# A change to a kernel

A Trainium2 kernel in raw Bass. Each change is traced through the code before it is run; then its result is given, and at the end why.

## The inputs

From the reference program:

~~~python
D_MODEL = 1024
BATCH = 1
SEQ = 512
DEPTH = 2
CHUNK = 64
CONV_W = 4
BR_W = 512
N_BRANCH = 3
DN_HEADS = 4
DN_DK = 128
DN_DV = 128
LRU_W = BR_W
LRU_BLOCKS = 8
LRU_BLK = LRU_W // LRU_BLOCKS
LRU_C = 8.0
LA_HEADS = 8
LA_HD = 64
LA_PAST = 8
LA_BAND = (LA_PAST + 1) * CHUNK
REL_CLIP = 128
MEM_LEN = 256
XA_HEADS = 4
XA_HD = D_MODEL // XA_HEADS
D_FF = 2816
ALPHA = (2 * DEPTH) ** 0.25
BETA = (8 * DEPTH) ** -0.25
LN_EPS = 1e-5
NORM_EPS = 1e-6
NEG_INF = -1e30
SPLITS = (DN_HEADS * DN_DK, DN_HEADS * DN_DK, DN_HEADS * DN_DV, DN_HEADS * DN_DV,
          DN_HEADS, DN_HEADS, LRU_W, LRU_W, LA_HEADS * LA_HD, LA_HEADS * LA_HD,
          LA_HEADS * LA_HD, N_BRANCH * D_MODEL)
N_IN = sum(SPLITS)
kernel_name = "hybrid_deltanet_rglru_chunkattn_deepnorm"
~~~

The reference program's inputs, by name, type and shape:

~~~text
x: float32 [1, 512, 1024]
mem: float32 [1, 256, 1024]
ln_g: float32 [2, 4, 1024]
ln_b: float32 [2, 4, 1024]
ffn_w12: float32 [2, 2, 1024, 5632]
ffn_w3: float32 [2, 2, 2816, 1024]
mix_w_in: float32 [2, 1024, 7688]
dn_conv_w: float32 [2, 4, 1536]
dn_a_log: float32 [2, 4]
dn_dt_bias: float32 [2, 4]
dn_norm_w: float32 [2, 128]
lru_conv_w: float32 [2, 4, 512]
lru_conv_b: float32 [2, 512]
lru_gate_w: float32 [2, 2, 8, 64, 64]
lru_gate_b: float32 [2, 2, 512]
lru_lambda: float32 [2, 512]
la_rel_bias: float32 [2, 8, 257]
w_branch: float32 [2, 3, 512, 1024]
mix_w_out: float32 [2, 1024, 1024]
xa_wq: float32 [2, 1024, 1024]
xa_wkv: float32 [2, 1024, 2048]
xa_wo: float32 [2, 1024, 1024]
~~~

## The kernel

This version passes the check below. Parts that the changes do not touch are left out, as marked.

~~~python
from contextlib import ExitStack, contextmanager
import numpy as np
import concourse.bass as bass
from concourse import mybir
F32 = mybir.dt.float32
F32R = mybir.dt.float32r
ALU = mybir.AluOpType
ACT = mybir.ActivationFunctionType
AX = mybir.AxisListType
P = 128
DEPTH = 2
SEQ = 512
DM = 1024
KD = DM // P
FF = 2816
KF = FF // P
# ... lines 17 to 19 left out
HA = 8
HDA = 64
# ... lines 22 to 25 left out
CH = SEQ // P
REL = 128
ALPHA = (2 * DEPTH) ** 0.25
LN_EPS = 1e-5
# ... lines 30 to 36 stand in the diff
PHASES = [("ffn_up0", 2 * KF, 2 * KF), ("ffn_down0", KD, 3 * KD), ("att_qk", 2 * KB, 2 * KB),
          ("att_v", CH, CH), ("lru_x", KB, KB), ("lru_g", KB, KB), ("mixer", 16 * HN, 13 * HN), ("mix_out", KD, KD), ("mem_k", KD, KD), ("x_qa", 4, 4),
          ("mem_v", 4, KD), ("x_qb", 4, 4), ("x_out", KD, KD), ("ffn_up1", 2 * KF, 2 * KF), ("ffn_down1", KD, 3 * KD)]
TILE0, UNIT0 = {}, {}
# ... lines 41 to 44 left out
TILES, UNITS = _t, _u
def mixer_tiles():
    tiles, unit = [], 0
    def add(kind, a, b, at=0, ends=True):
        nonlocal unit
        tiles.append((kind, a, b, unit, at))
        unit += ends
# ... lines 52 to 97 left out
    at = DN_PE.index((h, step))
    return min(FILL_END, 4 * PARTS[0] + FILL_LRU + sum(parts_before(*x) for x in DN_PE[:at + 1]))
def parts_before(h, step):
    return FILL_AHEAD.get((h, step), FILL.get(step, 0) if (h, step) in CORE else 0)
OWNER = {"ffn_up0": "d", "ffn_down0": "d", "att_qk": "a", "att_v": "a", "lru_x": "a", "lru_g": "a", "mixer": "both",
         "mix_out": "d", "mem_k": "a", "x_qa": "a", "mem_v": "a", "x_qb": "a", "x_out": "d",
         "ffn_up1": "d", "ffn_down1": "d"}
FREE_D, FREE_A = {}, {}
_d = _a = 0
for _name, _tiles, _units in PHASES:
    FREE_D[_name], FREE_A[_name] = _d, _a
    _d += {"d": _tiles, "a": 0, "both": MIXER_D[-1]}[OWNER[_name]]
    _a += {"a": _tiles, "d": 0, "both": MIXER_A[-1]}[OWNER[_name]]
FREED_D, FREED_A = _d, _a
P_LNG, P_LNB = 0, 4 * KD
# ... lines 113 to 120 left out
PAR = P_DT + 1
# ... lines 122 to 126 left out
X_VALUES_OUT = 2
X_QUERY_OUT = {4: 0, 5: 1, 7: 2, 9: 3}
X_OUT_AHEAD = {11: [(0, 0)], 12: [(1, 0)], 13: [(0, 1)], 14: [(1, 1)], 15: [(0, 2), (1, 2)]}
# ... lines 130 to 147 stand in the diff
        return ins.then_inc(self.sem, 1)
class Chain:
    def __init__(self, eng, handle):
        self.eng, self.sem, self.base, self.n = eng, handle, 0, 0
    def link(self, ins):
        self.n += 1
        ins.then_inc(self.sem, 1)
        self.eng.wait_ge(self.sem, self.base + self.n)
# ... lines 156 to 163 left out
def delta_steps(ahead, beside, core, tail, end):
    steps = [x for s in range(LEVELS) for x in beside(s, 0, -1)] + ahead(0)
# ... lines 166 to 175 left out
    steps = only(h, "v_turned", "kq", "inv0_turned")
# ... lines 177 to 195 left out
    steps = only(h, "t0", "c1", "qk", "q_dec")
# ... lines 197 to 221 left out
def trunk(nc, xT, memT, stream, par_d, ba_w_d, gate_w_d, table_d, const_d, ext_d, outT):
    with ExitStack() as ctx:
        def sem(name):
            return ctx.enter_context(nc.semaphore(name))
        def sb(name, shape, dt=F32, scope=ctx):
            return scope.enter_context(nc.sbuf_tensor(name, shape, dt))
        xf = sb("xf", [P, KD, SEQ])
        xh = sb("xh", [P, KD, SEQ], F32R)
        xl = sb("xl", [P, KD, SEQ], F32R)
        raw = sb("raw", [P, SLOTS, UNIT])
        wh = sb("wh", [P, SLOTS, UNIT], F32R)
        wl = sb("wl", [P, SLOTS, UNIT], F32R)
        const = sb("const", [P, CONST])
        par = sb("par", [P, PAR])
        sb("par_fill", [P, 40])
        tmp = [sb(f"tmp{n}", [P, SEQ]) for n in range(4)]
        y_sum = sb("y_sum", [P, SEQ])
        sq_sum = sb("sq_sum", [P, SEQ])
        ones = sb("ones", [P, P])
        mean_w = sb("mean_w", [P, P])
        eps_rms = sb("eps_rms", [P, 1])
        eps_l2 = sb("eps_l2", [P, 1])
        eps_0 = sb("eps_0", [P, 1])
        stat = sb("stat", [P, 5, CH])
        rooted = sb("rooted", [P, 1])
        rms_w = sb("rms_w", [P, 1])
        with ExitStack() as ffn:
            hh = sb("hh", [P, KF, SEQ], F32R, ffn)
            hl = sb("hl", [P, KF, SEQ], F32R, ffn)
# ... lines 251 to 266 left out
                bias = sb("bias", [P, HA, 2 * P], F32, att)
# ... lines 268 to 297 left out
        with ExitStack() as xa:
# ... lines 299 to 303 left out
            oh = sb("oh", [P, KD, SEQ], F32R, xa)
            ol = sb("ol", [P, KD, SEQ], F32R, xa)
# ... lines 306 to 313 left out
        ident = const[:, C_ID:C_ID + P]
# ... lines 315 to 320 left out
        const_loaded, par_loaded = sem("const_loaded"), sem("par_loaded")
        mix_par_loaded = [sem(f"mix_par_loaded{n}") for n in range(3)]
        ext_stored, bias_loaded, mem_loaded, out_stored = sem("ext_stored"), sem("bias_loaded"), sem("mem_loaded"), sem("out_stored")
        unit_loaded = [sem(f"unit_loaded{s}") for s in range(SLOTS)]
        hi_step, unit_split, unit_begun = sem("hi_step"), sem("unit_split"), sem("unit_begun")
        consts_set, waited_apart = sem("consts_set"), sem("waited_apart")
        acc_ready = Signal(sem("acc_ready"), TILES)
        freed_d = Signal(sem("freed_d"), FREED_D, start=4)
        freed_a = Signal(sem("freed_a"), FREED_A, start=4)
# ... lines 330 to 342 stand in the diff
        scores = Signal(sem("scores"), HA * CH)
        biased, row_max = Signal(sem("biased"), HA * CH), Signal(sem("row_max"), HA * CH)
        exps, probs = Signal(sem("exps"), HA * CH), Signal(sem("probs"), HA * CH)
        turned, turned_out = Signal(sem("turned"), HA * CH), Signal(sem("turned_out"), HA * CH)
        att_out = Signal(sem("att_out"), HA, start=1)
        yc_hi, yc_lo = Signal(sem("yc_hi"), KB), Signal(sem("yc_lo"), KB)
        lru_act, lru_dve = StepSignal(sem("lru_act"), LRU_ACT), StepSignal(sem("lru_dve"), LRU_DVE)
        lru_gates = Signal(sem("lru_gates"), 2 * KB)
        lam_arg, lam_exp, lam_ready = (Signal(sem(n), 1) for n in ("lam_arg", "lam_exp", "lam_ready"))
# ... lines 352 to 354 left out
        dn_pe, dn_act, dn_dve = (StepSignal(sem(n), steps) for n, steps in (("dn_pe", DN_PE), ("dn_act", DN_ACT), ("dn_dve", DN_DVE)))
        partial = Signal(sem("partial"), KD)
        merged, merged_hi, merged_lo = (Signal(sem(n), KD) for n in ("merged", "merged_hi", "merged_lo"))
        mem_hi, mem_lo = Signal(sem("mem_hi"), 1), Signal(sem("mem_lo"), 1)
        x_scores, x_row_max, x_exps, x_probs, x_turned, x_turned_out = (
            Signal(sem(n), HX * CH) for n in ("x_scores", "x_row_max", "x_exps", "x_probs", "x_turned", "x_turned_out"))
        x_att_out = Signal(sem("x_att_out"), 2 * HX, start=1)
        xo_hi, xo_lo = (Signal(sem(n), 2 * HX) for n in ("xo_hi", "xo_lo"))
        dve_step, act_step = sem("dve_step"), sem("act_step")
# ... lines 364 to 369 stand in the diff
            bank = bank[:, :]
            return bank.rearrange("p (c m) -> p c m", c=CH)
# ... lines 372 to 374 left out
        ROUNDS = DEPTH * UNITS // SLOTS
        block = ctx.enter_context(nc.Block())
        @block.sync
        def _(sp):
            x_rows = xT.rearrange("(k p) t -> p k t", p=P)
            for s in range(SLOTS):
                sp.dma_start(raw[:, s, :], stream[s]).then_inc(unit_loaded[s], 16)
                if s < 2:
                    half = slice(s * KD // 2, (s + 1) * KD // 2)
                    sp.dma_start(xf[:, half, :], x_rows[:, half, :]).then_inc(x_loaded[s], 16)
            with sp.Fori(1, ROUNDS) as i:
                for s in range(SLOTS):
                    sp.wait_ge(unit_split, i * SLOTS + (s - SLOTS + 1))
# ... lines 388 to 394 stand in the diff
        def _(pool):
            pool.dma_start(const[:, :], const_d).then_inc(const_loaded, 16)
            pool.memset(ones[:, :], 1.0).then_inc(consts_set, 1)
            pool.memset(mean_w[:, :], 1.0 / DM).then_inc(consts_set, 1)
            pool.memset(eps_rms[:, :], NORM_EPS).then_inc(consts_set, 1)
            pool.memset(eps_l2[:, :], 4 * NORM_EPS).then_inc(consts_set, 1)
            pool.memset(eps_0[:, :], 0.0).then_inc(consts_set, 1)
            pool.memset(rms_w[:, :], 4.0 / P).then_inc(consts_set, 1)
            def split(i, s):
                pool.tensor_scalar(wh[:, s, :], raw[:, s, :], 1.0, 0.0, ALU.mult, ALU.add).then_inc(hi_step, 1)
                pool.wait_ge(hi_step, i * SLOTS + (s + 1))
                pool.tensor_tensor(wl[:, s, :], raw[:, s, :], wh[:, s, :].bitcast(F32), ALU.subtract).then_inc(unit_split, 1)
# ... lines 407 to 415 left out
        def _(pe):
            def mm(out, w, x, start=True, stop=True):
                return pe.matmul(out, w, x, start=start, stop=stop, skip_group_check=True)
            def three(out, w_hi, w_lo, x_hi_, x_lo_, start, stop, begins=False, low_ready=None):
                first = mm(out, w_hi, x_hi_, start, False)
                if begins:
                    first.then_inc(unit_begun, 1)
                mm(out, w_lo, x_hi_, False, False)
                if low_ready is not None:
                    low_ready()
                return mm(out, w_hi, x_lo_, False, stop)
            def unit_here(layer, u):
                pe.wait_ge(unit_split, layer * UNITS + (u + 1))
            def unit(out, s, k_tiles, at, rhs, start, stop, ready=None, begins=True):
                for n, k in enumerate(k_tiles):
                    low_ready = None if ready is None else ready(k)
                    c = slice((at + n) * P, (at + n + 1) * P)
                    last = three(out, wh[:, s, c], wl[:, s, c], *rhs(k), start and n == 0,
                                 stop and n == len(k_tiles) - 1, begins=begins and n == 0, low_ready=low_ready)
                return last
            def of_x(k):
                return xh[:, k, :], xl[:, k, :]
            def halves_ready(l, hi, lo, at):
                def ready(k):
                    pe.wait_ge(hi.sem, hi.at(l, at + k + 1))
                    return lambda: pe.wait_ge(lo.sem, lo.at(l, at + k + 1))
                return ready
            def free_bank(l, name, t):
                sig, base = (freed_d, FREE_D[name]) if OWNER[name] == "d" else (freed_a, FREE_A[name])
                pe.wait_ge(sig.sem, sig.at(l, base) + t)
            def simple_tile(l, name, n, ready=None, cols=slice(0, SEQ), rhs=of_x, i=0):
# ... lines 447 to 455 stand in the diff
                    for n in range(4):
                        mm(acc[:, n, :], wh[:, n, k * P:(k + 1) * P], xl[:, k, :], False, False)
                low_ready = {}
                for k in range(together):
                    low_ready[k] = ready(k)
                    c = slice(k * P, (k + 1) * P)
                    for n in range(4):
                        if k == 0:
                            unit_here(l, UNIT0[name] + n)
                        first = mm(acc[:, n, :], wh[:, n, c], xh[:, k, :], k == 0, False)
                        if k == 0 and n == 0:
                            first.then_inc(unit_begun, 1)
                        mm(acc[:, n, :], wl[:, n, c], xh[:, k, :], False, False)
                    if k:
                        low_row(k - 1)
                low_row(together - 1)
                for n in range(4):
                    unit(acc[:, n, :], n, range(together, KD), together, of_x, False, True,
# ... lines 474 to 480 stand in the diff
                groups.append([(3, k) for k in range(together)])
                low_ready, low_waited = {}, set()
                for at, group in enumerate(groups + [[]]):
                    for n, k in group:
                        if n == 0:
                            low_ready[k] = ready(k)
# ... lines 487 to 489 left out
                        first = mm(acc[:, n, :], wh[:, n, c], xh[:, k, :], k == 0, False)
# ... lines 491 to 498 left out
                for n in range(4):
                    unit(acc[:, n, :], n, range(together, KD), together, of_x, False, True,
                         ready if n == 0 else None, begins=n > 0).then_inc(acc_ready.sem, 1)
            def out_projection(l, name, norm, tile, beside=None):
                with pe.Fori(0, KD // 4) as i:
                    for n in range(4):
                        free_bank(l, name, i * 4 + (n - 3))
# ... lines 506 to 529 stand in the diff
                    return unit(acc[:, n, :], n, range(KD), 0, rhs, True, True, ready if n == 0 else None)
# ... lines 531 to 537 stand in the diff
                inner_ready = halves_ready(l, inner_hi, inner_lo, which * KF)
                def tile(i, n):
# ... lines 540 to 551 stand in the diff
                for t in range(CH):
                    free_bank(l, "att_v", t - 3)
                for n in range(4):
                    unit_here(l, UNIT0["att_v"] + n)
                    for t in range(CH):
                        for m in range(2):
# ... lines 558 to 560 left out
                            first = mm(o, xh[:, k, tok], wh[:, n, c], k == 0, False)
# ... lines 562 to 888 left out
            def cross_attention(l):
# ... lines 890 to 920 left out
                for n in range(HX * CH):
# ... lines 922 to 929 left out
                        values(n // CH)
                    for tile, head in X_OUT_AHEAD.get(n, ()):
# ... lines 932 to 938 stand in the diff
                        free_bank(l, "x_out", n - 3)
# ... lines 940 to 946 stand in the diff
            pe.wait_ge(const_loaded, 16)
            with pe.Fori(0, DEPTH) as l:
# ... lines 949 to 961 left out
        HALF_STEP = 0.5 * 0.5 / ALPHA
# ... lines 963 to 965 left out
        def _(act):
            chain = Chain(act, act_step)
            def fn(out, in_, func, **kw):
                return act.activation(out, in_, func, **kw)
            def tile_ready(l, name, n):
                act.wait_ge(acc_ready.sem, acc_ready.at(l, TILE0[name] + 1) + n)
            def ffn_inner(l, which):
                up = f"ffn_up{which}"
                with act.Fori(0, KF // 2) as i:
                    for m in range(2):
                        tile_ready(l, up, i * 4 + 2 * m)
                        act.wait_ge(freed_d.sem, freed_d.at(l, FREE_D[up] + 2 * m) + i * 4)
                        fn(tmp[0][:, :], acc[:, 2 * m, :], ACT.Tanh, scale=0.5).then_inc(silu_th.sem, 1)
# ... lines 979 to 1003 stand in the diff
                for n in range(2 * KB):
                    tile_ready(l, "att_qk", n)
                    dst, scale = (aq[:, n, :], HDA ** -0.5) if n < KB else (ak[:, n - KB, :], 1.0)
                    fn(dst, acc[:, n % 4, :], ACT.Copy, scale=scale).then_inc(freed_a.sem, 1)
# ... lines 1008 to 1195 left out
                def split(d):
                    act.wait_ge(merged.sem, merged.at(l, d + 1))
                    fn(mh[:, d, :], xf[:, d, :], ACT.Copy).then_inc(merged_hi.sem, 1)
# ... lines 1199 to 1251 left out
            def mixer_loads(l):
# ... lines 1253 to 1255 left out
            act.sem_inc(freed_a.sem, 4)
            for k in range(KD):
# ... lines 1258 to 1268 stand in the diff
                act.dma_start(bias[:, :, :], bass.AP(tensor=ext_d.tensor, offset=0,
                                                     ap=[[1, P], [3 * P - 1, HA], [1, 2 * P]])).then_inc(bias_loaded, 16)
# ... lines 1271 to 1274 left out
                merge(l)
                memory_split(l)
# ... lines 1277 to 1284 stand in the diff
        @block.vector
        def _(dve):
            chain = Chain(dve, dve_step)
            link = chain.link
            tt_, ts_, stt_ = dve.tensor_tensor, dve.tensor_scalar, dve.scalar_tensor_tensor
            def tile_ready(l, name, n):
                dve.wait_ge(acc_ready.sem, acc_ready.at(l, TILE0[name] + 1) + n)
            def low(dst, whole, high):
                return tt_(dst, whole, high.bitcast(F32), ALU.subtract)
            def ffn_inner(l, which):
                up = f"ffn_up{which}"
                with dve.Fori(0, KF // 2) as i:
                    for m in range(2):
                        j = i * 2 + m
                        dve.wait_ge(silu_th.sem, silu_th.at(l, which * KF + 1) + j)
                        stt_(tmp[1][:, :], tmp[0][:, :], 1.0, acc[:, 2 * m, :], ALU.add, ALU.mult).then_inc(freed_d.sem, 1)
                        dve.wait_ge(freed_d.sem, freed_d.at(l, FREE_D[up] + 2 * m + 1) + i * 4)
                        tile_ready(l, up, i * 4 + (2 * m + 1))
                        tt_(tmp[2][:, :], tmp[1][:, :], acc[:, 2 * m + 1, :], ALU.mult).then_inc(freed_d.sem, 1)
# ... lines 1304 to 1350 stand in the diff
                link(tt_(t, e, t, ALU.mult))
                link(tt_(u, t, t, ALU.mult))
                link(ts_(e, u, 1.0 / 15, None, ALU.mult))
                for k in range(6, 0, -1):
                    link(stt_(e, e, 1.0 / (2 * k + 1), u, ALU.add, ALU.mult))
# ... lines 1356 to 1626 left out
                            done(dve.tensor_copy(state[:, :], B7[:, 0:P]), h, "s0")
# ... lines 1628 to 1668 left out
            dve.sem_inc(freed_d.sem, 4)
            dve.wait_ge(consts_set, 6)
            dve.wait_ge(const_loaded, 16)
            for k in range(KD):
                dve.wait_ge(x_hi.sem, k + 1)
# ... lines 1674 to 1681 stand in the diff
                delta(l)
                merge(l)
                dve.wait_ge(mem_hi.sem, mem_hi.at(l, 1))
                low(mel[:, :, :], mraw[:, :, :], meh[:, :, :]).then_inc(mem_lo.sem, 1)
# ... lines 1686 to 1693 stand in the diff
def pack(x, mem, ln_g, ln_b, ffn_w12, ffn_w3, mix_w_in, dn_conv_w, dn_a_log, dn_dt_bias, dn_norm_w, lru_conv_w,
         lru_conv_b, lru_gate_w, lru_gate_b, lru_lambda, la_rel_bias, w_branch, mix_w_out, xa_wq, xa_wkv, xa_wo):
    A = np.asarray
# ... lines 1697 to 1712 left out
    stream, par, ba, gw = [], [], [], []
# ... lines 1714 to 1726 left out
        for kind, a, b, _, at in MIXER:
# ... lines 1728 to 1766 left out
def kernel(**inputs):
# ... lines 1768 to 1771 left out
    ins = {n: nc.dram_tensor(n, a.shape, mybir.dt.from_np(a.dtype), kind="ExternalInput").ap() for n, a in arrays.items()}
# ... lines 1773 to 1778 left out
~~~

## The check

Each version is built for the chip and then run in the instruction-level simulator with its race detector on. The run must end, and the outputs must be finite and agree with the reference within bounds. A version can fail by a data race, a semaphore race, a deadlock, NaN or inf, wrong values, a read of memory that it has not written, or a refusal by the build. The simulator fills memory that was never written with NaN and refuses most reads of bytes that still belong to an earlier tile.

## Change 1, to the kernel above

~~~diff
--- before.py
+++ after.py
@@ -30,7 +30,7 @@
 NORM_EPS = 1e-6
 NEG = -1e30
 LRU_C = 8.0
-LAYER_LINKS = 189
+LAYER_LINKS = 211
 UNIT = 1024
 SLOTS = 4
 LEVELS = 7
@@ -130,18 +130,45 @@
 X_AHEAD = 2
 C_ID, C_CAUSAL, C_FLIP, C_LEVEL = 0, P, 2 * P, 3 * P
 CONST = (3 + LEVELS) * P
+HALF = SEQ // 2
+TILES_OF = {0: "ffn_down0", 2: "x_out"}
+SPLIT = {0: (KD - 1,), 1: (), 2: (KD - 3, KD - 2, KD - 1), 3: ()}
+def halves_of(norm):
+    return (0, 1) if SPLIT[norm] else (None,)
+def tokens(half):
+    return slice(0, SEQ) if half is None else slice(half * HALF, (half + 1) * HALF)
+def chunks(half):
+    return range(CH) if half is None else range(half * CH // 2, (half + 1) * CH // 2)
+def tile_steps(norm):
+    whole = [(norm, d, None) for d in range(KD) if d not in SPLIT[norm]]
+    return whole + [(norm, d, half) for half in halves_of(norm) for d in SPLIT[norm]]
+def tile_before(norm, d, half):
+    return norm, d - 1, half if d - 1 in SPLIT[norm] else None
+LN_TILES = [x for norm in range(4) for x in tile_steps(norm)]
+LN_ADDS = [x for x in LN_TILES if x[1]]
+LN_SQ_ADDS = [x for x in LN_ADDS if x[1] < KD - 1]
+LN_AHEAD = [x for x in LN_TILES if x[2] == 0]
+LN_STATS = [(norm, half) for norm in range(4) for half in halves_of(norm)]
+LN_RATES = [(norm, half, x) for norm, half in LN_STATS for x in range(2)]
+LN_ROWS = [(norm, half, d) for norm, half in LN_STATS for d in range(KD)]
+LN_ORDER = {
+    0: ["s0", "r0", 0, 1, 2, "t7", 3, "s1", 4, "r1", 5, 6, 7],
+    2: ["s0", "r0", 0, "t5", 1, "t6", 2, 3, "t7", 4, "s1", 5, "r1", 6, 7]}
+SUMS_AT, SPREAD_AT = 5, 13
 class Signal:
     def __init__(self, handle, per_layer, start=0):
         self.sem, self.per_layer, self.start = handle, per_layer, start
     def at(self, layer, n):
         return layer * self.per_layer + (self.start + n)
 class StepSignal:
-    def __init__(self, handle, steps):
-        self.sem, self.steps, self.next = handle, steps, 0
+    def __init__(self, handle, steps, start=0):
+        self.sem, self.steps, self.next, self.start = handle, steps, 0, start
         self.place = {step: n for n, step in enumerate(steps)}
         assert len(self.place) == len(steps)
-    def after(self, layer, *step):
-        return layer * len(self.steps) + (self.place[step] + 1)
+    def after(self, layer, *step, back=0):
+        return layer * len(self.steps) + (self.start + self.place[step] + 1 - back * len(self.steps))
+    def before(self, layer):
+        return layer * len(self.steps) + self.start
     def done(self, ins, *step):
         assert self.steps[self.next % len(self.steps)] == step, (step, self.steps[self.next % len(self.steps)])
         self.next += 1
@@ -330,13 +357,15 @@
         silu_th = Signal(sem("silu_th"), 2 * KF)
         inner_hi = Signal(sem("inner_hi"), 2 * KF)
         inner_lo = Signal(sem("inner_lo"), 2 * KF)
-        y_sq = Signal(sem("y_sq"), 4 * KD)
-        y_added, sq_added = (Signal(sem(n), 4 * n_) for n, n_ in (("y_added", KD - 1), ("sq_added", KD - 2)))
-        means_ready, sums_ready, x_whole = Signal(sem("means_ready"), 4), Signal(sem("sums_ready"), 4), Signal(sem("x_whole"), KD)
-        variance, deviation = Signal(sem("variance"), 4), Signal(sem("deviation"), 4)
-        rate_ready, rate_spread = Signal(sem("rate_ready"), 8), Signal(sem("rate_spread"), 8)
-        centred, affine = Signal(sem("centred"), 4 * KD), Signal(sem("affine"), 4 * KD)
-        x_hi, x_lo = Signal(sem("x_hi"), 4 * KD, KD), Signal(sem("x_lo"), 4 * KD, KD)
+        y_sq, y_added = StepSignal(sem("y_sq"), LN_TILES), StepSignal(sem("y_added"), LN_ADDS)
+        sq_added = StepSignal(sem("sq_added"), LN_SQ_ADDS)
+        ahead_ready, ahead_evicted = (StepSignal(sem(n), LN_AHEAD) for n in ("ahead_ready", "ahead_evicted"))
+        means_ready, sums_ready, variance, deviation = (
+            StepSignal(sem(n), LN_STATS) for n in ("means_ready", "sums_ready", "variance", "deviation"))
+        rate_ready, rate_spread = (StepSignal(sem(n), LN_RATES) for n in ("rate_ready", "rate_spread"))
+        x_whole = Signal(sem("x_whole"), KD)
+        centred, affine = (StepSignal(sem(n), LN_ROWS) for n in ("centred", "affine"))
+        x_hi, x_lo = (StepSignal(sem(n), LN_ROWS, start=KD) for n in ("x_hi", "x_lo"))
         ext_padded = Signal(sem("ext_padded"), 1)
         bias_flipped, bias_copied = Signal(sem("bias_flipped"), 4), Signal(sem("bias_copied"), 4)
         bias_masked = Signal(sem("bias_masked"), 1)
@@ -364,6 +393,12 @@
         acc = ctx.enter_context(nc.psum_tensor("acc", [P, 4, SEQ], F32))
         aux = ctx.enter_context(nc.psum_tensor("aux", [P, 4, SEQ], F32))
         B4, B5, B6, B7 = (aux[:, n, :] for n in range(4))
+        def half_bank(norm, d, half):
+            if half != 1:
+                return acc[:, d % 4, :]
+            return aux[:, 1, :] if d == KD - 1 else acc[:, SPLIT[norm].index(d), :]
+        def spread_bank(half, x):
+            return aux[:, x if half == 1 else 2 + x, :]
         def x_sc(n):
             return tmp[(n % 4) // 2][:, (n % 2) * MEM:(n % 2 + 1) * MEM]
         def tiles(bank):
@@ -388,7 +423,7 @@
                     sp.dma_start(raw[:, s, :], stream[i * SLOTS + s]).then_inc(unit_loaded[s], 16)
             out_rows = outT.rearrange("(k p) t -> p k t", p=P)
             for d in range(KD):
-                sp.wait_ge(affine.sem, affine.at(DEPTH - 1, 3 * KD + d + 1))
+                sp.wait_ge(affine.sem, affine.after(DEPTH - 1, 3, None, d))
                 sp.dma_start(out_rows[:, d, :], xf[:, d, :]).then_inc(out_stored, 16)
             sp.wait_ge(out_stored, KD * 16)
         @block.gpsimd
@@ -447,9 +482,114 @@
                 free_bank(l, name, i * 4 + (n - 3))
                 unit_here(l, i * 4 + (UNIT0[name] + n))
                 unit(acc[:, n % 4, cols], n % SLOTS, range(KD), 0, rhs, True, True, ready).then_inc(acc_ready.sem, 1)
+            def normed(l, norm, half=None):
+                back = 1 if norm < 0 else 0
+                def ready(k):
+                    step = norm % 4, half, k
+                    pe.wait_ge(x_hi.sem, x_hi.after(l, *step, back=back))
+                    return lambda: pe.wait_ge(x_lo.sem, x_lo.after(l, *step, back=back))
+                return ready
+            def x_half(half):
+                return lambda k: (xh[:, k, tokens(half)], xl[:, k, tokens(half)])
+            def first_pairs(l, name, half, ready, groups, behind, slots=True):
+                low_ready, low_waited = {}, set()
+                for at, group in enumerate(groups + [[]]):
+                    for n, k in group:
+                        if n == 0:
+                            low_ready[k] = ready(k)
+                        if k == 0 and half != 1:
+                            unit_here(l, UNIT0[name] + n)
+                        c = slice(k * P, (k + 1) * P)
+                        first = mm(acc[:, n, tokens(half)], wh[:, n, c], xh[:, k, tokens(half)], k == 0, False)
+                        if k == 0 and n == 0 and half != 1:
+                            first.then_inc(unit_begun, 1)
+                        mm(acc[:, n, tokens(half)], wl[:, n, c], xh[:, k, tokens(half)], False, False)
+                    for n, k in groups[at - 1] if at else []:
+                        if k not in low_waited:
+                            low_waited.add(k)
+                            low_ready[k]()
+                        mm(acc[:, n, tokens(half)], wh[:, n, k * P:(k + 1) * P], xl[:, k, tokens(half)], False, k == KD - 1)
+                    if at in behind:
+                        behind[at](l)
+            def first_rows(l, name, half, ready, together):
+                for n in range(4):
+                    unit(acc[:, n, tokens(half)], n, range(together, KD), together, x_half(half), False, True,
+                         ready if n == 0 else None, begins=n > 0).then_inc(acc_ready.sem, 1)
+            def first_halves(l, name, norm):
+                before = TILES_OF[norm - 1]
+                pe.wait_ge(freed_d.sem, freed_d.at(l, FREE_D[before] + KD - 1))
+                if OWNER[name] == "a":
+                    free_bank(l, name, 0)
+                last_unit = 3
+                groups = [[(n, k) for n in range(3)] for k in range(last_unit)]
+                groups.append([(n, last_unit) for n in range(3)] + [(3, k) for k in range(last_unit + 1)])
+                groups += [[(n, k) for n in range(4)] for k in range(last_unit + 1, KD)]
+                first_pairs(l, name, 0, normed(l, norm - 1, 0), groups,
+                            {1: lambda l: half_sums(l, norm - 1, 1), 5: lambda l: half_spread(l, norm - 1, 1)})
+                together = KD - 2
+                ready = normed(l, norm - 1, 1)
+                first_pairs(l, name, 1, ready, [[(n, k) for n in range(4)] for k in range(together)], {})
+                first_rows(l, name, 1, ready, together)
+            def half_free(l, norm, d, half):
+                if half == 0:
+                    free_bank(l, TILES_OF[norm], d - 3)
+                elif d < KD - 1:
+                    at = SPLIT[norm].index(d)
+                    if at == 0:
+                        free_bank(l, TILES_OF[norm], SPLIT[norm][0])
+                    else:
+                        pe.wait_ge(ahead_evicted.sem, ahead_evicted.after(l, norm, SPLIT[norm][at - 1], 0))
+            def half_sums(l, norm, half):
+                pe.wait_ge(sq_added.sem, sq_added.after(l, *tile_before(norm, KD - 1, half)))
+                for n, c in enumerate(chunks(half)):
+                    mm(aux[:, 0, n:n + 1], sq_sum[:, c * P:(c + 1) * P], mean_w[:, 0:1], n == 0, False)
+                pe.wait_ge(y_added.sem, y_added.after(l, norm, KD - 1, half))
+                for n, c in enumerate(chunks(half)):
+                    last = mm(aux[:, 0, 2 + n:3 + n], y_sum[:, c * P:(c + 1) * P], mean_w[:, 0:1], False, True)
+                means_ready.done(last, norm, half)
+                pe.wait_ge(y_sq.sem, y_sq.after(l, norm, KD - 1, half))
+                for n, c in enumerate(chunks(half)):
+                    last = mm(aux[:, 0, n:n + 1], tmp[3][:, c * P:(c + 1) * P], mean_w[:, 0:1], False, True)
+                sums_ready.done(last, norm, half)
+            def half_spread(l, norm, half):
+                for x in range(2):
+                    pe.wait_ge(rate_ready.sem, rate_ready.after(l, norm, half, x))
+                    for c in chunks(half):
+                        last = mm(spread_bank(half, x)[:, c * P:(c + 1) * P], stat[:, 3 + x, c:c + 1].broadcast_to([P, P]), ident)
+                    rate_spread.done(last, norm, half, x)
+            def split_tiles(l, name, norm, pieces):
+                tiles_ = SPLIT[norm]
+                for half in range(2):
+                    steps = [(d, u, k, at, ready) for d in tiles_ for u, k, at, ready in pieces(d)]
+                    for n, (d, u, k, at, ready) in enumerate(steps):
+                        opens = n == 0 or steps[n - 1][0] != d
+                        new_unit = n == 0 or steps[n - 1][1] != u
+                        closes = n == len(steps) - 1 or steps[n + 1][0] != d
+                        if opens:
+                            half_free(l, norm, d, half)
+                        if new_unit and half == 0:
+                            unit_here(l, u)
+                        if ready is not None and half == 0:
+                            ready(k)()
+                        c = slice(at * P, (at + 1) * P)
+                        w, o = u % SLOTS, half_bank(norm, d, half)[:, tokens(half)]
+                        hi, lo = (x[:, k, tokens(half)] for x in inner_of(name))
+                        last = three(o, wh[:, w, c], wl[:, w, c], hi, lo, opens, closes,
+                                     begins=new_unit and (half == 0) == (n == 0))
+                        if closes:
+                            if half == 0:
+                                ahead_ready.done(last, norm, d, 0)
+                            else:
+                                last.then_inc(acc_ready.sem, 1)
+                        if half == 1 and n == SUMS_AT:
+                            half_sums(l, norm, 0)
+                        if half == 1 and n == SPREAD_AT:
+                            half_spread(l, norm, 0)
+            def inner_of(name):
+                return (oh, ol) if name == "x_out" else (hh, hl)
             def first_four(l, name, norm):
                 free_bank(l, name, 0)
-                ready = halves_ready(l, x_hi, x_lo, (norm - 1) * KD)
+                ready = normed(l, norm - 1)
                 together = KD - 2
                 def low_row(k):
                     low_ready[k]()
@@ -474,7 +614,7 @@
                          ready if n == 0 else None, begins=n > 0).then_inc(acc_ready.sem, 1)
             def first_by_arrival(l, name, norm):
                 free_bank(l, name, 0)
-                ready = halves_ready(l, x_hi, x_lo, (norm - 1) * KD)
+                ready = normed(l, norm - 1)
                 together = KD - 2
                 early = [(n, k) for n in range(3) for k in range(together)]
                 groups = [[(n, k) for n, k in early if max(2 * n, k) == at] for at in range(together)]
@@ -506,24 +646,24 @@
                         tile(i, n).then_inc(acc_ready.sem, 1)
                 norm_sums(l, norm, beside)
             def norm_sums(l, norm, beside=None):
-                pe.wait_ge(sq_added.sem, sq_added.at(l, (norm + 1) * (KD - 2)))
+                pe.wait_ge(sq_added.sem, sq_added.after(l, norm, KD - 2, None))
                 for c in range(CH):
                     mm(aux[:, c, 0:1], sq_sum[:, c * P:(c + 1) * P], mean_w[:, 0:1], True, False)
-                pe.wait_ge(y_added.sem, y_added.at(l, (norm + 1) * (KD - 1)))
+                pe.wait_ge(y_added.sem, y_added.after(l, norm, KD - 1, None))
                 for c in range(CH):
                     last = mm(acc[:, 3, c:c + 1], y_sum[:, c * P:(c + 1) * P], mean_w[:, 0:1])
-                last.then_inc(means_ready.sem, 1)
-                pe.wait_ge(y_sq.sem, y_sq.at(l, (norm + 1) * KD))
+                means_ready.done(last, norm, None)
+                pe.wait_ge(y_sq.sem, y_sq.after(l, norm, KD - 1, None))
                 for c in range(CH):
                     last = mm(aux[:, c, 0:1], tmp[3][:, c * P:(c + 1) * P], mean_w[:, 0:1], False, True)
-                last.then_inc(sums_ready.sem, 1)
+                sums_ready.done(last, norm, None)
                 if beside is not None:
                     beside(l)
                 for n in range(2):
-                    pe.wait_ge(rate_ready.sem, rate_ready.at(l, 2 * norm + n + 1))
+                    pe.wait_ge(rate_ready.sem, rate_ready.after(l, norm, None, n))
                     for c in range(CH):
                         last = mm(aux[:, 2 + n, c * P:(c + 1) * P], stat[:, 3 + n, c:c + 1].broadcast_to([P, P]), ident)
-                    last.then_inc(rate_spread.sem, 1)
+                    rate_spread.done(last, norm, None, n)
             def one_unit(l, name, rhs, ready):
                 def tile(i, n):
                     unit_here(l, i * 4 + (UNIT0[name] + n))
@@ -531,7 +671,7 @@
                 return tile
             def ffn(l, which, norm):
                 up, down = f"ffn_up{which}", f"ffn_down{which}"
-                (first_four if which else first_by_arrival)(l, up, norm)
+                (first_halves if which else first_by_arrival)(l, up, norm)
                 with pe.Fori(1, KF // 2) as i:
                     for n in range(4):
                         simple_tile(l, up, n, i=i)
@@ -540,12 +680,20 @@
                     parts = [range(0, 8), range(8, 16), range(16, KF)]
                     for m, ks in enumerate(parts):
                         unit_here(l, i * 12 + (UNIT0[down] + 3 * n + m))
-                        last = unit(acc[:, n, :], (3 * n + m) % SLOTS, ks, 0, lambda k: (hh[:, k, :], hl[:, k, :]),
+                        last = unit(acc[:, n % 4, :], (3 * n + m) % SLOTS, ks, 0, lambda k: (hh[:, k, :], hl[:, k, :]),
                                     m == 0, m == 2, inner_ready if n == 0 else None)
                     return last
-                out_projection(l, down, norm, tile)
+                if not SPLIT[norm]:
+                    out_projection(l, down, norm, tile)
+                    return
+                for n in range(KD - 1):
+                    free_bank(l, down, n - 3)
+                    tile(0, n).then_inc(acc_ready.sem, 1)
+                def pieces(d):
+                    return [(UNIT0[down] + 3 * d + k // 8, k, k % 8, None) for k in range(KF)]
+                split_tiles(l, down, norm, pieces)
             def attention(l):
-                first_four(l, "att_qk", 1)
+                first_halves(l, "att_qk", 1)
                 ba_product(l)
                 for n in range(KB, 2 * KB):
                     simple_tile(l, "att_qk", n)
@@ -932,7 +1080,7 @@
                         out_ahead(l, tile, head)
             def x_out_projection(l):
                 done = 2 * (HX - 1)
-                for n in range(KD):
+                for n in range(KD - len(SPLIT[2])):
                     if n < X_AHEAD:
                         last = unit(acc[:, n, :], n, range(done, KD), done, of_o, False, True, o_ready(l), begins=n > 0)
                     else:
@@ -940,7 +1088,7 @@
                         unit_here(l, UNIT0["x_out"] + n)
                         last = unit(acc[:, n % 4, :], n % SLOTS, range(KD), 0, of_o, True, True)
                     last.then_inc(acc_ready.sem, 1)
-                norm_sums(l, 2)
+                split_tiles(l, "x_out", 2, lambda d: [(UNIT0["x_out"] + d, k, k, None) for k in range(KD)])
             pe.sem_inc(att_out.sem, 1)
             pe.sem_inc(x_att_out.sem, 1)
             pe.wait_ge(consts_set, 6)
@@ -979,25 +1127,47 @@
                         act.wait_ge(freed_d.sem, freed_d.at(l, FREE_D[up] + 2 * m + 2) + i * 4)
                         fn(hh[:, i * 2 + m, :], tmp[2][:, :], ACT.Copy).then_inc(inner_hi.sem, 1)
             def out_projection(l, name, norm):
+                def square(d, half):
+                    if half == 0:
+                        act.wait_ge(ahead_evicted.sem, ahead_evicted.after(l, norm, d, 0))
+                    else:
+                        act.wait_ge(freed_d.sem, freed_d.at(l, FREE_D[name] + 1 + d))
+                    if d >= 2:
+                        act.wait_ge(sq_added.sem, sq_added.after(l, *tile_before(norm, d, half)))
+                    t = tokens(half)
+                    y_sq.done(fn((tmp[3] if d else sq_sum)[:, t], xf[:, d, t], ACT.Square), norm, d, half)
+                for _, d, half in tile_steps(norm):
+                    if half != 1:
+                        square(d, half)
+                fn(rooted[:, :], eps_l2[:, :], ACT.Sqrt, bias=eps_0[:, :])
+                return square
+            def layer_norm(l, norm, beside=None, loads=None, square=None):
+                def root(half):
+                    cs = slice(chunks(half)[0], chunks(half)[-1] + 1)
+                    act.wait_ge(variance.sem, variance.after(l, norm, half))
+                    deviation.done(fn(stat[:, 2, cs], stat[:, 2, cs], ACT.Sqrt, bias=eps_0[:, :]), norm, half)
+                def row(d, half):
+                    t = tokens(half)
+                    act.wait_ge(centred.sem, centred.after(l, norm, half, d))
+                    c = norm * KD + d
+                    affine.done(fn(xf[:, d, t], xf[:, d, t], ACT.Identity, scale=par[:, P_LNG + c:P_LNG + c + 1],
+                                   bias=par[:, P_LNB + c:P_LNB + c + 1]), norm, half, d)
+                    act.wait_ge(affine.sem, affine.after(l, norm, half, d))
+                    x_hi.done(fn(xh[:, d, t], xf[:, d, t], ACT.Copy), norm, half, d)
+                root(halves_of(norm)[0])
+                act.wait_ge(par_loaded, l * 16 + 16)
+                if SPLIT[norm]:
+                    for step in LN_ORDER[norm][2:]:
+                        if step == "s1":
+                            root(1)
+                            if loads is not None:
+                                loads(l)
+                        elif isinstance(step, int):
+                            row(step, 0)
+                        elif step[0] == "t":
+                            square(int(step[1]), 1)
                 for d in range(KD):
-                    act.wait_ge(freed_d.sem, freed_d.at(l, FREE_D[name] + 1 + d))
-                    if d >= 2:
-                        act.wait_ge(sq_added.sem, sq_added.at(l, norm * (KD - 2) + d - 1))
-                    fn(tmp[3][:, :] if d else sq_sum[:, :], xf[:, d, :], ACT.Square).then_inc(y_sq.sem, 1)
-                fn(rooted[:, :], eps_l2[:, :], ACT.Sqrt, bias=eps_0[:, :])
-            def layer_norm(l, norm, beside=None, loads=None):
-                act.wait_ge(variance.sem, variance.at(l, norm + 1))
-                fn(stat[:, 2, :], stat[:, 2, :], ACT.Sqrt, bias=eps_0[:, :]).then_inc(deviation.sem, 1)
-                if loads is not None:
-                    loads(l)
-                act.wait_ge(par_loaded, l * 16 + 16)
-                for d in range(KD):
-                    act.wait_ge(centred.sem, centred.at(l, norm * KD + d + 1))
-                    c = norm * KD + d
-                    fn(xf[:, d, :], xf[:, d, :], ACT.Identity, scale=par[:, P_LNG + c:P_LNG + c + 1],
-                       bias=par[:, P_LNB + c:P_LNB + c + 1]).then_inc(affine.sem, 1)
-                    act.wait_ge(affine.sem, affine.at(l, norm * KD + d + 1))
-                    fn(xh[:, d, :], xf[:, d, :], ACT.Copy).then_inc(x_hi.sem, 1)
+                    row(d, halves_of(norm)[-1])
                     if beside is not None:
                         beside(l, d)
             def attention(l):
@@ -1258,11 +1428,11 @@
                 act.wait_ge(x_loaded[2 * k // KD], 16)
                 fn(xh[:, k, :], xf[:, k, :], ACT.Copy).then_inc(x_hi.sem, 1)
             with act.Fori(0, DEPTH) as l:
-                act.wait_ge(x_hi.sem, x_hi.at(l, 0))
+                act.wait_ge(x_hi.sem, x_hi.before(l))
                 act.dma_start(par[:, :], par_d[l]).then_inc(par_loaded, 16)
                 ffn_inner(l, 0)
-                out_projection(l, "ffn_down0", 0)
-                layer_norm(l, 0, loads=mixer_loads)
+                square = out_projection(l, "ffn_down0", 0)
+                layer_norm(l, 0, loads=mixer_loads, square=square)
                 act.wait_ge(ext_padded.sem, ext_padded.at(l, 1))
                 act.dma_start(ext_d, ext[:, :]).then_inc(ext_stored, 16)
                 act.wait_ge(ext_stored, l * 16 + 16)
@@ -1277,8 +1447,8 @@
                 out_projection(l, "mix_out", 1)
                 layer_norm(l, 1, keys_out)
                 cross_attention(l)
-                out_projection(l, "x_out", 2)
-                layer_norm(l, 2)
+                square = out_projection(l, "x_out", 2)
+                layer_norm(l, 2, square=square)
                 ffn_inner(l, 1)
                 out_projection(l, "ffn_down1", 3)
                 layer_norm(l, 3)
@@ -1304,47 +1474,89 @@
                         dve.wait_ge(inner_hi.sem, inner_hi.at(l, which * KF + 1) + j)
                         low(hl[:, j, :], tmp[2][:, :], hh[:, j, :]).then_inc(inner_lo.sem, 1)
             def out_projection(l, name, norm, factor, parts=False):
-                for d in range(KD):
+                def tile(d, half):
+                    t = tokens(half)
                     if parts:
                         tt_(xf[:, d, :], xh[:, d, :].bitcast(F32), xl[:, d, :].bitcast(F32), ALU.add).then_inc(x_whole.sem, 1)
                         dve.wait_ge(x_whole.sem, x_whole.at(l, 1) + d)
-                    tile_ready(l, name, d)
-                    stt_(xf[:, d, :], acc[:, d % 4, :], factor, xf[:, d, :], ALU.mult, ALU.add).then_inc(freed_d.sem, 1)
+                    if half == 0:
+                        dve.wait_ge(ahead_ready.sem, ahead_ready.after(l, norm, d, 0))
+                    else:
+                        tile_ready(l, name, d)
+                    evicted = stt_(xf[:, d, t], half_bank(norm, d, half)[:, t], factor, xf[:, d, t], ALU.mult, ALU.add)
+                    if half == 0:
+                        ahead_evicted.done(evicted, norm, d, 0)
+                    else:
+                        evicted.then_inc(freed_d.sem, 1)
                     if d == 0:
-                        continue
-                    dve.wait_ge(freed_d.sem, freed_d.at(l, FREE_D[name] + 1 + d))
+                        return
+                    if half == 0:
+                        dve.wait_ge(ahead_evicted.sem, ahead_evicted.after(l, norm, d, 0))
+                    else:
+                        dve.wait_ge(freed_d.sem, freed_d.at(l, FREE_D[name] + 1 + d))
+                    before = tile_before(norm, d, half)
                     if d >= 2:
-                        dve.wait_ge(y_added.sem, y_added.at(l, norm * (KD - 1) + d - 1))
-                    tt_(y_sum[:, :], xf[:, 0, :] if d == 1 else y_sum[:, :], xf[:, d, :], ALU.add).then_inc(y_added.sem, 1)
+                        dve.wait_ge(y_added.sem, y_added.after(l, *before))
+                    y_added.done(tt_(y_sum[:, t], xf[:, 0, t] if d == 1 else y_sum[:, t], xf[:, d, t], ALU.add), norm, d, half)
                     if d == KD - 1:
-                        continue
-                    dve.wait_ge(y_sq.sem, y_sq.at(l, norm * KD + d + 1))
+                        return
+                    dve.wait_ge(y_sq.sem, y_sq.after(l, norm, d, half))
                     if d >= 2:
-                        dve.wait_ge(sq_added.sem, sq_added.at(l, norm * (KD - 2) + d - 1))
-                    tt_(sq_sum[:, :], sq_sum[:, :], tmp[3][:, :], ALU.add).then_inc(sq_added.sem, 1)
-            def layer_norm(l, norm):
-                dve.wait_ge(means_ready.sem, means_ready.at(l, norm + 1))
-                dve.wait_ge(sums_ready.sem, sums_ready.at(l, norm + 1))
-                link(dve.tensor_copy(stat[:, 0, :], acc[:, 3, 0:CH]))
-                link(tt_(stat[:, 1, :], stat[:, 0, :], stat[:, 0, :], ALU.mult))
-                link(stt_(stat[:, 2, :], stat[:, 1, :], -1.0, aux[:, :, 0:1].rearrange("p c a -> p (c a)"), ALU.mult, ALU.add))
-                ts_(stat[:, 2, :], stat[:, 2, :], 0.0, LN_EPS / ALPHA ** 2, ALU.max, ALU.add).then_inc(variance.sem, 1)
-                dve.wait_ge(deviation.sem, deviation.at(l, norm + 1))
-                dve.reciprocal(stat[:, 3, :], stat[:, 2, :]).then_inc(rate_ready.sem, 1)
-                dve.wait_ge(rate_ready.sem, rate_ready.at(l, 2 * norm + 1))
-                tt_(stat[:, 4, :], stat[:, 0, :], stat[:, 3, :], ALU.mult).then_inc(rate_ready.sem, 1)
-                def split(d):
-                    dve.wait_ge(x_hi.sem, x_hi.at(l, norm * KD + d + 1))
-                    low(xl[:, d, :], xf[:, d, :], xh[:, d, :]).then_inc(x_lo.sem, 1)
-                dve.wait_ge(rate_spread.sem, rate_spread.at(l, 2 * norm + 1))
+                        dve.wait_ge(sq_added.sem, sq_added.after(l, *before))
+                    sq_added.done(tt_(sq_sum[:, t], sq_sum[:, t], tmp[3][:, t], ALU.add), norm, d, half)
+                for _, d, half in tile_steps(norm):
+                    if half != 1:
+                        tile(d, half)
+                return tile
+            def layer_norm(l, norm, tile=None):
+                def sums(half):
+                    cs = slice(chunks(half)[0], chunks(half)[-1] + 1)
+                    mean, sq = ((acc[:, 3, 0:CH], aux[:, :, 0:1].rearrange("p c a -> p (c a)")) if half is None else
+                                (aux[:, 0, 2:4], aux[:, 0, 0:2]))
+                    dve.wait_ge(means_ready.sem, means_ready.after(l, norm, half))
+                    dve.wait_ge(sums_ready.sem, sums_ready.after(l, norm, half))
+                    link(dve.tensor_copy(stat[:, 0, cs], mean))
+                    link(tt_(stat[:, 1, cs], stat[:, 0, cs], stat[:, 0, cs], ALU.mult))
+                    link(stt_(stat[:, 2, cs], stat[:, 1, cs], -1.0, sq, ALU.mult, ALU.add))
+                    variance.done(ts_(stat[:, 2, cs], stat[:, 2, cs], 0.0, LN_EPS / ALPHA ** 2, ALU.max, ALU.add), norm, half)
+                def rates_of(half):
+                    cs = slice(chunks(half)[0], chunks(half)[-1] + 1)
+                    dve.wait_ge(deviation.sem, deviation.after(l, norm, half))
+                    rate_ready.done(dve.reciprocal(stat[:, 3, cs], stat[:, 2, cs]), norm, half, 0)
+                    dve.wait_ge(rate_ready.sem, rate_ready.after(l, norm, half, 0))
+                    rate_ready.done(tt_(stat[:, 4, cs], stat[:, 0, cs], stat[:, 3, cs], ALU.mult), norm, half, 1)
+                def split(d, half):
+                    t = tokens(half)
+                    dve.wait_ge(x_hi.sem, x_hi.after(l, norm, half, d))
+                    x_lo.done(low(xl[:, d, t], xf[:, d, t], xh[:, d, t]), norm, half, d)
+                def row(d, half):
+                    t = tokens(half)
+                    if d == 0:
+                        dve.wait_ge(rate_spread.sem, rate_spread.after(l, norm, half, 0))
+                    link(tt_(xf[:, d, t], xf[:, d, t], spread_bank(half, 0)[:, t], ALU.mult))
+                    if d == 0:
+                        dve.wait_ge(rate_spread.sem, rate_spread.after(l, norm, half, 1))
+                    centred.done(tt_(xf[:, d, t], xf[:, d, t], spread_bank(half, 1)[:, t], ALU.subtract), norm, half, d)
+                    if d >= 1:
+                        split(d - 1, half)
+                if SPLIT[norm]:
+                    for step in LN_ORDER[norm]:
+                        if isinstance(step, int):
+                            row(step, 0)
+                        elif step[0] == "s":
+                            sums(int(step[1]))
+                        elif step[0] == "r":
+                            rates_of(int(step[1]))
+                        else:
+                            tile(int(step[1]), 1)
+                    split(KD - 1, 0)
+                else:
+                    sums(None)
+                    rates_of(None)
+                last = halves_of(norm)[-1]
                 for d in range(KD):
-                    link(tt_(xf[:, d, :], xf[:, d, :], B6, ALU.mult))
-                    if d == 0:
-                        dve.wait_ge(rate_spread.sem, rate_spread.at(l, 2 * norm + 2))
-                    tt_(xf[:, d, :], xf[:, d, :], B7, ALU.subtract).then_inc(centred.sem, 1)
-                    if d >= 1:
-                        split(d - 1)
-                split(KD - 1)
+                    row(d, last)
+                split(KD - 1, last)
             def softplus(out, x, e, t, u, n_rows):
                 link(ts_(t, e, 2.0, None, ALU.add))
                 link(dve.reciprocal(t, t))
@@ -1674,8 +1886,8 @@
                 low(xl[:, k, :], xf[:, k, :], xh[:, k, :]).then_inc(x_lo.sem, 1)
             with chain.loop(DEPTH, LAYER_LINKS) as l:
                 ffn_inner(l, 0)
-                out_projection(l, "ffn_down0", 0, HALF_STEP)
-                layer_norm(l, 0)
+                tile = out_projection(l, "ffn_down0", 0, HALF_STEP)
+                layer_norm(l, 0, tile)
                 dve.wait_ge(par_loaded, l * 16 + 16)
                 attention(l)
                 rg_lru(l)
@@ -1686,8 +1898,8 @@
                 out_projection(l, "mix_out", 1, GATE_STEP, parts=True)
                 layer_norm(l, 1)
                 cross_attention(l)
-                out_projection(l, "x_out", 2, 1.0 / ALPHA)
-                layer_norm(l, 2)
+                tile = out_projection(l, "x_out", 2, 1.0 / ALPHA)
+                layer_norm(l, 2, tile)
                 ffn_inner(l, 1)
                 out_projection(l, "ffn_down1", 3, HALF_STEP)
                 layer_norm(l, 3)
~~~

### Trace

1. The hunks, in order.
 - LAYER_LINKS goes from 189 to 211.
 - New step tables, with SPLIT[0]=(7,) and SPLIT[2]=(5,6,7); StepSignal gains start, back and before.
 - The norm semaphores become StepSignals; ahead_ready and ahead_evicted are new.
 - half_bank and spread_bank choose among acc 0-3 and aux 0-3.
 - SP waits on affine.after.
 - PE gains normed, first_pairs, first_rows, first_halves, half_free, half_sums, half_spread and split_tiles. norm_sums is rewritten; ffn, attention and x_out call the new helpers.
 - ACT: square, root and row by half; mixer_loads moves to "s1".
 - DVE: tile, sums, rates_of, split and row by half.
 - The callers pass square and tile on.

2. Links. A whole norm links 3 in `sums` and 8 in `row`, 11 in all. A split norm links 6 and 16, 22 in all. Two split norms add 22, and 189+22=211. The count agrees.

3. StepSignal values. LN_ROWS has 16+8+16+8=48 entries. `normed(l,-1)` gives step (3,None,k) with back=1: at l=0, k=0 the wait is 8+40+1-48=1, met by the eight initial increments. At l=1, k=7 it is 48+8+48-48=56, the last row of layer 0. `x_hi.before(l)` is 48l+8, all earlier rows. The `done` orders match: DVE and ACT finish eight half-0 rows before half 1; tiles run whole, half 0, half 1, as `tile_steps` lists them.

4. Do split tiles overwrite a live bank? With start=4, `free_bank(t=d-3)` needs d-3 real frees, so tile d-4 is evicted. Norm 0, tile 7: half 0 goes to acc 3 after tile 3; half 1 goes to aux 1. Norm 2: half 0 uses acc 1, 2, 3. Half 1 of tile 5 uses acc 0 after `free_bank(..., 5)`, so tile 4 is evicted. Half 1 of tile 6 uses acc 1 after `ahead_evicted.after(l, norm, 5, 0)`. Half 1 of tile 7 uses aux 1 with no wait of its own. In norm 0 its last readers were the previous norm's, and PE has already waited on their x_lo. In norm 2 the cross attention lines are left out; PE has waited for x_out evictions, which DVE issues after its cross attention work, and ACT's readers are not printed. Nothing printed shows a live reader there.

5. Weight slots over two passes. Norm 0 keeps units 21, 22, 23 (relative) through both halves. `begins=new_unit and (half == 0) == (n == 0)` increments at half 0 for unit 21, then at half 1 for 22 (n=8) and 23 (n=16): three in all. Unit 21 beginning releases only 20. Units 22 and 23 replace 18 and 19, which were released when 19 and 20 began, so they arrive without any begin of the tail. The next phase's unit 3 replaces 23 and is needed only in group 3; its release is the begin of unit 0 in group 0. Norm 2 behaves alike with one unit per tile. first_halves increments once in half 0 and three times in first_rows of half 1, four in all. Each release follows the last matmul on the slot, and the Trainium skill's TensorE page states that MATMULs start and complete in program order.

6. Written bits. In first_halves half 0 covers k=0..7 for every n before half 1 begins; half 1's start at k=0 clears the whole bank's bits but not data, per the Trainium skill on PSUM, and half 0 accumulates no more. In half_sums, column 0 opens with start and clears aux 0; column 1 and columns 2-3 find clear bits and overwrite; the last pair adds to columns 0-1. Only aux 0 is open there, while the interleaved tile is in acc 0 or aux 1. This closes.

7. Does half_spread(1) destroy aux 0 or aux 1 data? It writes columns 256-511. `rate_ready` for half 1 follows DVE `sums(1)`, which read aux 0. `sums(1)` waits on means_ready, which waits y_added(7,1), issued after DVE's wait for the aux 1 eviction. Half-0 rows read aux 2 and 3 at that time, so no bank is shared. In half_spread(0), x=0 fills aux 2 and x=1 fills aux 3; the first DVE multiply reads aux 2 only, and the subtract waits for x=1.

8. Can PE's first_halves touch acc early? Its wait is FREE_D+7 real frees. In norm 2 that covers tiles 5 and 6 of half 1 (acc 0, 1); the ahead tiles in acc 2 and 3 were evicted before x_hi of half 0. Tile 7 half 1 is in aux 1. For att_qk, `free_bank(l, name, 0)` also waits for the freed_a increments of the layer before; ACT's Tanh reads in ffn_up0 are covered by the freed_d wait, through silu_th.

9. Deadlock by hand, norm 2.
 - PE half 1, n=5: half_sums(0) needs DVE and ACT on (6,0) and (7,0), both issued before DVE `s0`. At n=8 it needs ahead_evicted(5,0), earlier still. At n=13 it needs r0, which needs ACT root(0), reached after the half-0 squares.
 - DVE: s0, r0, row 0, t5, row 1, t6, rows 2-3, t7, row 4, s1. t5 needs y_sq(5,1); ACT does it after row 0, whose centred is already issued.
 - PE in first_halves: group 1 needs x_hi 1 and x_lo 0 (split at row 1), then half_sums(1) needs t7, which precedes s1. half_spread(1) sits after group 5: it needs x_hi 5 and x_lo 4, both from row 5, then r1, which comes next.
 - Norm 0: row 2, t7, row 3, s1, row 4, r1, row 5. PE's group 5 needs row 5, after r1; DVE reaches row 5 without spread(1). Half-1 row 0 comes only after row 7. No cycle.

10. Scratch reuse. tmp[3] halves are disjoint columns. square(5,1) waits for sq_added of (4,None) and square(6,1) for (5,1). tmp[3] of (7,0) is read by half_sums(0), while later squares in this norm write half 1 only; ACT passes root(1) only after sums_ready(1). y_sum and sq_sum are split the same way. In xf, half-0 rows write columns 0-255 while t5, t6 and t7 write 256-511. stat slices 0:2 and 2:4 are disjoint.

11. Could mixer_loads, perhaps landing where hh or hl lay, come too early? It now follows root(1), hence variance(1) and sums_ready(1), hence every half-1 matmul of ffn_down0. It is not earlier than the last reader.

12. Same-engine reads. Row d of half 0 reads xf after waits on freed_d or ahead_evicted. DVE `sums` is linked, and the second rate waits on the first. Each DVE tensor_tensor or stt has one PSUM input. Row's overwrite of xf follows the squares through sums_ready. Operand forms at N=256 only narrow earlier ones.

13. Forecast. The riskiest new access is half 1 of tile 7 in aux 1, later overwritten by the half-1 spread; `pe.wait_ge(rate_ready.sem, ...)`, behind y_added(7,1), orders the overwrite after the eviction. Slot retention closes with the begins rule. The remaining doubt lies in left-out cross attention and ba_product lines. No fault was found, so a pass is expected.

Verdict before the run: it passes the check (chance of passing: 86 in 100).

### Result

The version passed the check.

## Why change 1 passed

A near version failed with a data race:

~~~text
PsumBankConflict: PSUM bank conflict (core 0): DVE READ(acc) and the earlier PE WRITE(acc) both use PSUM bank 3, partitions 0-31, and nothing orders them: the earlier instruction is PE instruction #1602 and engine DVE is only synchronized with PE instructions through #1584.
Prior Instruction I-1228 :  PE Matmult out=[dt.float32@acc_set+1792:[[2048, 128], [1, 256]]] in=[dt.float32r@hl_set+2816:[[11264, 128], [1, 256]], dt.float32r@wh_set+1664:[[4096, 128], [1, 128]]] start_tensor_calc=False stop_tensor_calc=False tile_size=(128, 128) tile_position=(0, 0) 
[cut]
~~~

From that version to this one (the hunks that bear on the fault; 7 others are left out):

~~~diff
--- before.py
+++ after.py
@@ -393,4 +394,10 @@
         aux = ctx.enter_context(nc.psum_tensor("aux", [P, 4, SEQ], F32))
         B4, B5, B6, B7 = (aux[:, n, :] for n in range(4))
+        def half_bank(norm, d, half):
+            if half != 1:
+                return acc[:, d % 4, :]
+            return aux[:, 1, :] if d == KD - 1 else acc[:, SPLIT[norm].index(d), :]
+        def spread_bank(half, x):
+            return aux[:, x if half == 1 else 2 + x, :]
         def x_sc(n):
             return tmp[(n % 4) // 2][:, (n % 2) * MEM:(n % 2 + 1) * MEM]
@@ -521,15 +531,24 @@
                 first_pairs(l, name, 1, ready, [[(n, k) for n in range(4)] for k in range(together)], {})
                 first_rows(l, name, 1, ready, together)
+            def half_free(l, norm, d, half):
+                if half == 0:
+                    free_bank(l, TILES_OF[norm], d - 3)
+                elif d < KD - 1:
+                    at = SPLIT[norm].index(d)
+                    if at == 0:
+                        free_bank(l, TILES_OF[norm], SPLIT[norm][0])
+                    else:
+                        pe.wait_ge(ahead_evicted.sem, ahead_evicted.after(l, norm, SPLIT[norm][at - 1], 0))
             def half_sums(l, norm, half):
                 pe.wait_ge(sq_added.sem, sq_added.after(l, *tile_before(norm, KD - 1, half)))
                 for n, c in enumerate(chunks(half)):
-                    mm(aux[:, n, half:half + 1], sq_sum[:, c * P:(c + 1) * P], mean_w[:, 0:1], True, False)
+                    mm(aux[:, 0, n:n + 1], sq_sum[:, c * P:(c + 1) * P], mean_w[:, 0:1], n == 0, False)
                 pe.wait_ge(y_added.sem, y_added.after(l, norm, KD - 1, half))
                 for n, c in enumerate(chunks(half)):
-                    last = mm(aux[:, 2, HALF + n:HALF + n + 1], y_sum[:, c * P:(c + 1) * P], mean_w[:, 0:1])
+                    last = mm(aux[:, 0, 2 + n:3 + n], y_sum[:, c * P:(c + 1) * P], mean_w[:, 0:1], False, True)
                 means_ready.done(last, norm, half)
                 pe.wait_ge(y_sq.sem, y_sq.after(l, norm, KD - 1, half))
                 for n, c in enumerate(chunks(half)):
-                    last = mm(aux[:, n, half:half + 1], tmp[3][:, c * P:(c + 1) * P], mean_w[:, 0:1], False, True)
+                    last = mm(aux[:, 0, n:n + 1], tmp[3][:, c * P:(c + 1) * P], mean_w[:, 0:1], False, True)
                 sums_ready.done(last, norm, half)
             def half_spread(l, norm, half):
@@ -547,6 +566,6 @@
                         new_unit = n == 0 or steps[n - 1][1] != u
                         closes = n == len(steps) - 1 or steps[n + 1][0] != d
-                        if opens and half == 0:
-                            free_bank(l, name, d - 3)
+                        if opens:
+                            half_free(l, norm, d, half)
                         if new_unit and half == 0:
                             unit_here(l, u)
@@ -554,5 +573,5 @@
                             ready(k)()
                         c = slice(at * P, (at + 1) * P)
-                        w, o = u % SLOTS, acc[:, d % 4, tokens(half)]
+                        w, o = u % SLOTS, half_bank(norm, d, half)[:, tokens(half)]
                         hi, lo = (x[:, k, tokens(half)] for x in inner_of(name))
                         last = three(o, wh[:, w, c], wl[:, w, c], hi, lo, opens, closes,
@@ -1465,5 +1484,5 @@
                     else:
                         tile_ready(l, name, d)
-                    evicted = stt_(xf[:, d, t], acc[:, d % 4, t], factor, xf[:, d, t], ALU.mult, ALU.add)
+                    evicted = stt_(xf[:, d, t], half_bank(norm, d, half)[:, t], factor, xf[:, d, t], ALU.mult, ALU.add)
                     if half == 0:
                         ahead_evicted.done(evicted, norm, d, 0)
~~~

It holds because the two halves of a split tile lie in different banks. After `ahead_ready.done(last, norm, d, 0)` PE goes on to half 1 while DVE evicts half 0. For tile 7 of norm 0, half 0 is in acc bank 3 and `return aux[:, 1, :] if d == KD - 1 else acc[:, SPLIT[norm].index(d), :]` puts half 1 in aux bank 1. In norm 2, half 1 of tiles 5 and 6 takes acc 0 and acc 1; `half_free` waits for tile 4's eviction, then for `ahead_evicted` of tile 5.

The near version used `acc[:, d % 4, tokens(half)]` for both halves. In its message, `acc_set+1792` is 3*512+256: bank 3, half 1. `hl_set+2816` is 5*512+256, so k=5, and `wh_set+1664` is slot 1, column block 5. DVE is synchronized through PE #1584 and the conflicting write is #1602, 18 instructions later: six k steps of three matmuls. DVE's access is therefore likely the eviction of tile 7, half 0, which `ahead_ready` alone gates. The columns are disjoint, but the message's rule, and the Trainium skill's PSUM page, go by bank and 32-partition quadrant, not by address. The simulator pass settles nothing about the chip.

The trace in hindsight. The forecast was right. Step 4 decided it: it places half 0 of tile 7 in acc 3 and half 1 in aux 1, and gives norm 2's banks with their waits. It names no DVE eviction running beside PE's half-1 writes, the race of the near version. Step 12 is false in "Each DVE tensor_tensor or stt has one PSUM input": the `y_added`, `sq_added` and `x_lo` operations read none; the true statement for the changed lines is at most one. Step 6 says that the interleaved tile is in acc 0 or aux 1; that holds for `half_sums` of half 0 only, since `half_sums` of half 1 runs in `first_halves` while acc 0, 1 and 2 are being filled. Its conclusion stands, because those banks are not aux 0. The counts 211, 48, 56, the three begins and the seven frees recount correctly. Step 4 on norm 2's aux 1, step 5 on what a begin releases, and step 11 on where the loads land rest on left-out lines; the pass shows only that the checker met no fault there.

To carry over. When a PSUM tile is split by columns so that one engine evicts one half while TensorE fills the other, check that the halves lie in different banks and that each new bank's last reader is waited for.
